# PSUM bank layout, matmul order and evacuation of the per-level score products in the bidirectional recurrence

A Trainium2 kernel in Tile, reviewed for correctness before it was run.

## The reference

~~~python
import jax, jax.numpy as jnp
from jax import lax
import numpy as np
D_MODEL = 1024
BATCH = 1
SEQ = 128
DEPTH = 1
DEC_BATCH = 1
DEC_SEQ = 512
PAST_LEN = 256
GRID_W = 64
WIN_H = 8
WIN_W = 16
HEAD_DIM = 64
A_HEADS = 8
A_WIDTH = A_HEADS * HEAD_DIM
R_HEADS = 4
R_KEY_DIM = 64
R_VAL_DIM = 64
R_WIDTH = R_HEADS * R_KEY_DIM
F_GROUPS = 4
F_GROUP_DIM = 64
F_WIDTH = F_GROUPS * F_GROUP_DIM
MIX_WIDTH = A_WIDTH + R_WIDTH + F_WIDTH
IN_COLS = 4 * A_WIDTH + 5 * R_WIDTH + 2 * F_WIDTH
CHUNK = 64
Q_BLOCK = 128
EPS = 1e-6
kernel_name = "hybrid_natten_hgrn2_fnet_diffusion_step"
def _rmsnorm(x, g):
    x32 = x.astype(jnp.float32)
    y = x32 * lax.rsqrt(jnp.mean(x32 * x32, axis=-1, keepdims=True) + EPS)
    return (y * g.astype(jnp.float32)).astype(x.dtype)
def _split_columns(p):
    sizes = [A_WIDTH] * 4 + [R_WIDTH] * 5 + [F_WIDTH] * 2
    out, start = [], 0
    for s in sizes:
        out.append(p[..., start:start + s])
        start += s
    return out
def _heads(t, n):
    return t.reshape(t.shape[:-1] + (n, t.shape[-1] // n))
def _context_attention(q, k, v):
    B, S, H, dh = q.shape
    nb = S // Q_BLOCK
    qb = q.reshape(B, nb, Q_BLOCK, H, dh).transpose(1, 0, 2, 3, 4)
    scale = dh ** -0.5
    def blk(qi):
        s = jnp.einsum('bqhd,bkhd->bhqk', qi, k).astype(jnp.float32) * scale
        p = jax.nn.softmax(s, axis=-1).astype(v.dtype)
        return jnp.einsum('bhqk,bkhd->bqhd', p, v)
    o = lax.map(blk, qb)
    return o.transpose(1, 0, 2, 3, 4).reshape(B, S, H, dh)
def _neighbourhood_attention(q, k, v, k_ctx, v_ctx, rpb):
    B, N, H, dh = q.shape
    rows = N // GRID_W
    kh = min(WIN_H, rows)
    qg = q.reshape(B, rows, GRID_W, H, dh)
    kg = k.reshape(B, rows, GRID_W, H, dh)
    vg = v.reshape(B, rows, GRID_W, H, dh)
    cols = jnp.arange(GRID_W)
    c0 = jnp.clip(cols - WIN_W // 2, 0, GRID_W - WIN_W)
    col_in = (cols[None, :] >= c0[:, None]) & (cols[None, :] < c0[:, None] + WIN_W)
    col_idx = jnp.clip(cols[None, :] - cols[:, None] + WIN_W - 1, 0, 2 * WIN_W - 2)
    scale = dh ** -0.5
    def one_row(r):
        r0 = jnp.clip(r - kh // 2, 0, rows - kh)
        q_r = lax.dynamic_index_in_dim(qg, r, axis=1, keepdims=False)
        k_r = lax.dynamic_slice_in_dim(kg, r0, kh, axis=1)
        v_r = lax.dynamic_slice_in_dim(vg, r0, kh, axis=1)
        row_idx = r0 + jnp.arange(kh) - r + WIN_H - 1
        bias = rpb[:, row_idx[:, None, None], col_idx[None]]
        s_lat = jnp.einsum('bqhd,bjkhd->bhqjk', q_r, k_r).astype(jnp.float32) * scale
        s_lat = s_lat + bias.transpose(0, 2, 1, 3)[None].astype(jnp.float32)
        s_lat = jnp.where(col_in[:, None, :], s_lat, -jnp.inf)
        s_ctx = jnp.einsum('bqhd,bphd->bhqp', q_r, k_ctx).astype(jnp.float32) * scale
        s = jnp.concatenate([s_lat.reshape(B, H, GRID_W, kh * GRID_W), s_ctx], axis=-1)
        p = jax.nn.softmax(s, axis=-1).astype(v.dtype)
        v_all = jnp.concatenate([v_r.reshape(B, kh * GRID_W, H, dh), v_ctx], axis=1)
        return jnp.einsum('bhqk,bkhd->bqhd', p, v_all)
    o = lax.map(one_row, jnp.arange(rows))
    return o.transpose(1, 0, 2, 3, 4).reshape(B, N, H, dh)
def _hgrn_gates(z, lb):
    log_f = jnp.logaddexp(jnp.log(lb), jnp.log1p(-lb) + jax.nn.log_sigmoid(z))
    k = (1.0 - lb) * jax.nn.sigmoid(-z)
    return log_f, k
def _hgrn_scan(q, k, v, log_f, s0):
    B, N, H, _ = q.shape
    nc = N // CHUNK
    def to_chunks(t):
        return t.reshape(B, nc, CHUNK, H, t.shape[-1]).transpose(1, 0, 3, 2, 4)
    causal = jnp.tril(jnp.ones((CHUNK, CHUNK), dtype=bool))
    def step(s, inp):
        qc, kc, vc, gc = inp
        G = jnp.cumsum(gc, axis=2)
        diff = G[:, :, :, None, :] - G[:, :, None, :, :]
        decay = jnp.exp(jnp.where(causal[:, :, None], diff, -jnp.inf))
        attn = jnp.einsum('bhtd,bhsd,bhtsd->bhts', qc, kc, decay)
        o = jnp.einsum('bhtd,bhde->bhte', qc * jnp.exp(G), s) + jnp.einsum('bhts,bhse->bhte', attn, vc)
        G_last = G[:, :, -1:, :]
        s_new = jnp.exp(G_last[:, :, 0, :])[..., None] * s + jnp.einsum(
            'bhsd,bhse->bhde', kc * jnp.exp(G_last - G), vc)
        return s_new, o
    s_fin, o = lax.scan(step, s0, (to_chunks(q), to_chunks(k), to_chunks(v), to_chunks(log_f)))
    o = o.transpose(1, 0, 3, 2, 4).reshape(B, N, H, v.shape[-1])
    return o, s_fin
def _hgrn_bidir(qr, zf, zb, ir, lb_f, lb_b, s0):
    f32 = jnp.float32
    q = jax.nn.silu(_heads(qr.astype(f32), R_HEADS))
    v = _heads(ir.astype(f32), R_HEADS)
    s0 = s0.astype(f32)
    lf_f, k_f = _hgrn_gates(_heads(zf.astype(f32), R_HEADS), lb_f.reshape(R_HEADS, R_KEY_DIM))
    lf_b, k_b = _hgrn_gates(_heads(zb.astype(f32), R_HEADS), lb_b.reshape(R_HEADS, R_KEY_DIM))
    flip = lambda t: t[:, ::-1]
    o_f, s_f = _hgrn_scan(q, k_f, v, lf_f, s0[:, 0])
    o_b, s_b = _hgrn_scan(flip(q), flip(k_b), flip(v), flip(lf_b), s0[:, 1])
    return o_f + flip(o_b), jnp.stack([s_f, s_b], axis=1)
def _fourier(u, w_f):
    B, N, _ = u.shape
    ug = u.astype(jnp.float32).reshape(B, N, F_GROUPS, F_GROUP_DIM)
    y = jnp.fft.fftn(ug, axes=(1, 3), norm='ortho').real.reshape(B, N, F_WIDTH).astype(u.dtype)
    return y @ w_f
def _trunk_layer(x, mod, g_pre, w_in, rpb, lb_f, lb_b, g_hgrn, w_fnet, w_out, g_post,
                 ctx_kv=None, ctx_state=None):
    shift, scale, gate = jnp.split(mod, 3, axis=-1)
    h = _rmsnorm(x, g_pre) * (1 + scale) + shift
    proj = h @ w_in
    qa, ka, va, ga, qr, zf, zb, ir, gr, uf, gf = _split_columns(proj)
    qa, ka, va = _heads(qa, A_HEADS), _heads(ka, A_HEADS), _heads(va, A_HEADS)
    B, N, _ = x.shape
    if ctx_kv is None:
        oa = _context_attention(qa, ka, va)
        s0 = jnp.zeros((B, 2, R_HEADS, R_KEY_DIM, R_VAL_DIM), jnp.float32)
    else:
        oa = _neighbourhood_attention(qa, ka, va, ctx_kv[0], ctx_kv[1], rpb)
        s0 = ctx_state
    o_r, s_fin = _hgrn_bidir(qr, zf, zb, ir, lb_f, lb_b, s0)
    o_r = _rmsnorm(o_r, g_hgrn.reshape(R_HEADS, R_VAL_DIM)).reshape(B, N, R_WIDTH).astype(x.dtype)
    o_f = _fourier(uf, w_fnet)
    mixed = jnp.concatenate([
        oa.reshape(B, N, A_WIDTH) * jax.nn.silu(ga),
        o_r * jax.nn.silu(gr),
        o_f * jax.nn.silu(gf)], axis=-1)
    out = mixed @ w_out
    x = x + gate * _rmsnorm(out, g_post)
    return x, ka, va, s_fin
def setup_inputs(seed: int = 0) -> dict:
    key = jax.random.key(seed)
    ks = jax.random.split(key, 17)
    nrm = jax.random.normal
    f32 = jnp.float32
    return {
        'x_prompt': nrm(ks[0], (BATCH, SEQ, D_MODEL), f32),
        'x_sample': nrm(ks[1], (DEC_BATCH, DEC_SEQ, D_MODEL), f32),
        'cache_attn_k': nrm(ks[2], (DEC_BATCH, DEPTH, PAST_LEN, A_HEADS, HEAD_DIM), f32),
        'cache_attn_v': nrm(ks[3], (DEC_BATCH, DEPTH, PAST_LEN, A_HEADS, HEAD_DIM), f32),
        'state_hgrn': 0.5 * nrm(ks[4], (DEC_BATCH, DEPTH, 2, R_HEADS, R_KEY_DIM, R_VAL_DIM), f32),
        'c': nrm(ks[5], (DEC_BATCH, D_MODEL), f32),
        'c_ctx': nrm(ks[6], (D_MODEL,), f32),
        'w_ada': 0.5 * D_MODEL ** -0.5 * nrm(ks[7], (DEPTH, D_MODEL, 3 * D_MODEL), f32),
        'b_ada': 0.02 * nrm(ks[8], (DEPTH, 3 * D_MODEL), f32),
        'g_pre': 1.0 + 0.02 * nrm(ks[9], (DEPTH, D_MODEL), f32),
        'w_in': D_MODEL ** -0.5 * nrm(ks[10], (DEPTH, D_MODEL, IN_COLS), f32),
        'rpb': 0.1 * nrm(ks[11], (DEPTH, A_HEADS, 2 * WIN_H - 1, 2 * WIN_W - 1), f32),
        'lb_logits': nrm(ks[12], (2, DEPTH, R_WIDTH), f32),
        'g_hgrn': 1.0 + 0.02 * nrm(ks[13], (DEPTH, R_WIDTH), f32),
        'w_fnet': F_WIDTH ** -0.5 * nrm(ks[14], (DEPTH, F_WIDTH, F_WIDTH), f32),
        'w_out': MIX_WIDTH ** -0.5 * nrm(ks[15], (DEPTH, MIX_WIDTH, D_MODEL), f32),
        'g_post': 1.0 + 0.02 * nrm(ks[16], (DEPTH, D_MODEL), f32),
    }
def reference(x_prompt, x_sample, cache_attn_k, cache_attn_v, state_hgrn, c, c_ctx,
              w_ada, b_ada, g_pre, w_in, rpb, lb_logits, g_hgrn, w_fnet, w_out, g_post):
    lb = jnp.cumsum(jax.nn.softmax(lb_logits.astype(jnp.float32), axis=1), axis=1)
    lb = jnp.maximum(lb - lb[:, :1], 0.0)
    yp, ys = x_prompt, x_sample
    new_k, new_v, new_s = [], [], []
    for l in range(DEPTH):
        params = (g_pre[l], w_in[l], rpb[l], lb[0, l], lb[1, l], g_hgrn[l], w_fnet[l], w_out[l], g_post[l])
        mod_ctx = jax.nn.silu(c_ctx) @ w_ada[l] + b_ada[l]
        yp, k_l, v_l, s_l = _trunk_layer(yp, mod_ctx, *params)
        new_k.append(k_l)
        new_v.append(v_l)
        new_s.append(s_l.astype(x_prompt.dtype))
        mod_lat = (jax.nn.silu(c) @ w_ada[l] + b_ada[l])[:, None, :]
        ys, _, _, _ = _trunk_layer(ys, mod_lat, *params,
                                   ctx_kv=(cache_attn_k[:, l], cache_attn_v[:, l]),
                                   ctx_state=state_hgrn[:, l])
    new_cache_k = jnp.stack(new_k, axis=1)
    new_cache_v = jnp.stack(new_v, axis=1)
    new_state_hgrn = jnp.stack(new_s, axis=1)
    return (yp, ys, new_cache_k, new_cache_v, new_state_hgrn)
_drawn_inputs = setup_inputs
def setup_inputs(seed=0):
    import zlib
    import numpy as np
    out = dict(_drawn_inputs(seed))
    spreads = {}
    factors = {'state_hgrn': 27.651,
     'g_pre': 2.856,
     'rpb': 8.0,
     'g_hgrn': 26.296,
     'g_post': 23.794,
     'cache_attn_k': 8.0,
     'cache_attn_v': 8.0}
    for name, (base, spread) in spreads.items():
        noise = np.random.default_rng([zlib.crc32(name.encode()), seed]).standard_normal(out[name].shape)
        drawn = base * np.exp(spread * noise) if base else spread * noise
        out[name] = __import__('jax').numpy.asarray(drawn.astype(out[name].dtype))
    for name, factor in factors.items():
        out[name] = (out[name] * factor).astype(out[name].dtype)
    return out
~~~

## The kernel before

This version passed the check below.

Parts that the change does not touch are left out, as marked.

~~~python
import numpy as np
from contextlib import ExitStack
import concourse.bass as bass
import concourse.tile as tile
from concourse import mybir
from concourse.masks import make_identity
from concourse._compat import with_exitstack
F32 = mybir.dt.float32
F32R = mybir.dt.float32r
U32 = mybir.dt.uint32
ACT = mybir.ActivationFunctionType
ALU = mybir.AluOpType
AX = mybir.AxisListType
PSUM = bass.MemoryType.PSUM
P = 128
D = 1024
KT = 8
NT = 640
EPS = 1e-6
LEVELS = [1, 2, 4, 8, 16, 32, 64]
BLOCKS = ["zf0", "zf1", "zb0", "qr0", "zb1", "qr1", "ir0", "ir1", "gr0", "gr1", "va0", "qa0", "ka0", "ga0", "gf0", "va1",
          "qa1", "ka1", "ga1", "gf1", "va2", "qa2", "ka2", "ga2", "ga3", "va3", "qa3", "ka3", "uf0", "uf1"]
TOKENS = ("ir",)
WB = {"raw": 2, "hi": 3, "lo": 3, "t": 18, "pe": 2, "o": 4, "cf": 3, "pb": 5, "pf": 3, "s": 8, "m": 4, "row": 2, "tbl": 1, "pT": 8, "vs": 2, "kc": 4}
RAW = ["vs", "pT", "pT", "pT"] * 4
EARLY = 3
FILL = "zb0 qr0 zb1 qr1 ir0 P0 P1 ga0 P2 gr0 gr1 ga1 P3 gf0 gf1 uf0 F0 ga2 ga3"
WG = 18
AHEAD = 2
LAT = {"row": 0.5, "h": 4.5, "lvl": 3.6, "z": 3.0, "pd": 4.5, "evac": 1.2, "kt": 1.2, "st": 3.0, "norm": 3.5,
       "prep": 5.0, "sm": 4.0, "pT": 1.6, "mx": 2.0}
IN_ORDER = False
TCKW = {"schedule_with_timeline_sim": True}
class Order:
    def __init__(self):
        self.now, self.streams, self.events = 0.0, [], {}
    def add(self, gen):
        self.streams.append([gen, self.now])
    def set(self, name, lat):
        self.events[name] = self.now + lat
    def until(self, t):
        return max(0.0, t - self.now)
    def run(self):
        while self.streams:
# ... lines 45 to 47 left out
            times = [s[1] for s in self.streams if not isinstance(s[1], str)]
            self.now = max(self.now, min(times))
            s = next(s for s in self.streams if not isinstance(s[1], str) and s[1] <= self.now)
            try:
                y = next(s[0])
            except StopIteration:
                self.streams.remove(s)
                continue
            s[1] = y if isinstance(y, str) else self.now + (y or 0.0)
@with_exitstack
def mixer_kernel(ctx: ExitStack, tc: tile.TileContext, A, O):
    nc = tc.nc
    sc, ve, gp, te, sy = nc.scalar, nc.vector, nc.gpsimd, nc.tensor, nc.sync
    cp = ctx.enter_context(tc.tile_pool(name="cp", bufs=1))
    big = ctx.enter_context(tc.tile_pool(name="big", bufs=1))
    wp = ctx.enter_context(tc.tile_pool(name="wp", bufs=1))
    tp = ctx.enter_context(tc.tile_pool(name="tp", bufs=WB["t"]))
    sp = ctx.enter_context(tc.tile_pool(name="sp", bufs=WB["s"]))
    ps = ctx.enter_context(tc.tile_pool(name="ps", bufs=8, space=PSUM))
    od = Order()
    NE, QE, KE, CE = ve, gp, gp, gp
# ... lines 69 to 72 left out
    def T(cols=NT, dt=F32, tag=""):
        return tp.tile([P, NT], dt, tag="t", name=nm("t" + tag))[:, :cols]
    def PE_():
        return tp.tile([P, 512], F32, tag="pe", name=nm("pe"), bufs=WB["pe"])
    def S(cols):
        if cols <= 16:
            return sp.tile([P, 16], F32, tag="s", name=nm("s"))[:, :cols]
        return sp.tile([P, 320], F32, tag="m", name=nm("m"), bufs=WB["m"])[:, :cols]
    def C():
        return sp.tile([P, 256], F32, tag="cf", name=nm("cf"), bufs=WB["cf"])
    def PB(tag="b"):
        return ps.tile([P, 512], F32, tag=tag, name=nm("pb"), bufs=WB["p" + tag])
    last_tr = [None]
    def mm(out, lhsT, rhs, start=True, stop=True):
        n, m = rhs.free_size(), lhsT.free_size()
        od.now += 1e-3 * (n * 0.4167 * 4 if rhs.dtype == F32 else max(n * 0.4167, m * 0.83)) + 2e-3
        return te.matmul(out, lhsT, rhs, start=start, stop=stop).ins
    def follow(chain, ins):
        if chain:
            tc.add_manual_dep(ins, chain[-1].name, mybir.DependencyInfo(mybir.DependencyClass.NoSync,
                                                                        mybir.DependencyReason.DATA), reason="turns")
        chain.append(ins)
    def tr(out, src):
        od.now += 0.107
        last_tr[0] = te.transpose(out, src, ident).ins
    def split(src, hi, lo, hi_eng=None, lo_eng=None):
        (sc.copy if hi_eng is None else hi_eng.tensor_copy)(hi, src)
        (ve if lo_eng is None else lo_eng).tensor_sub(lo, src, hi.bitcast(F32))
    ident = cp.tile([P, P], F32, tag="ident", name="ident")
    make_identity(nc, ident)
    def const(name, shape, dt=F32, dma=gp.dma_start):
        t = cp.tile([P, *shape], dt, tag=name, name=name)
# ... lines 105 to 112 left out
    RS = [slice(0, 64), slice(64, 128)]
    eps = cp.tile([P, 1], F32, tag="eps", name="eps")
# ... lines 115 to 130 left out
    def load_raw(src, tag, shape=(KT, P)):
        t = (tp if tag == "vs" else wp).tile([P, *shape], F32, tag=tag, name=nm(tag), bufs=WB[tag])
        with tc.issue_after(wdma[-1]) if wdma else ExitStack():
            wdma.append(sy.dma_start(t, src).ins)
        return t
    def split_w(raw, lo_eng=None, shape=(KT, P), tags=("hi", "lo")):
        hi, lo = [wp.tile([P, *shape], F32R, tag=t, name=nm(t), bufs=WB[t]) for t in tags]
        split(raw, hi, lo, lo_eng=lo_eng)
        return hi, lo
    def load_w(src, lo_eng=None, shape=(KT, P), tags=("raw", "hi", "lo")):
        return split_w(load_raw(src, tags[0], shape), lo_eng, shape, tags[1:])
    def load(t, src):
        with tc.issue_after(wdma[-1]) if wdma else ExitStack():
            sy.dma_start(t, src)
    def mod_cols(out, w):
        t = od.now
        for k in range(KT):
            o = out[32 * (k % 4):32 * (k % 4) + 32, :]
            mm(o, csil[:, k, :], w[:, k, :], start=(k < 4), stop=(k >= 4))
        od.now = t + 0.45
    shift, G, rstd = const("shift", [KT, 2]), const("G", [KT, 2]), const("rstd", [5])
    hT = [big.tile([P, KT, NT], F32R, tag=f"hT{j}", name=f"hT{j}") for j in range(2)]
    xa, xb = [T(tag="xa") for _ in range(5)], [T(384, tag="xb") for _ in range(5)]
    def xcols(i, k):
        return (xa[i] if k < 5 else xb[i])[:, k % 5 * P:k % 5 * P + P]
    zf_w, zf_acc = [], [[PB("f"), PB("f")], [PB("f"), PB()]]
    def mm3(out, w, k, u, first, last):
        for a, (ww, hh) in enumerate(((w[0], 0), (w[0], 1), (w[1], 0))):
            mm(out, ww[:, k, :], hT[hh][:, k, 320 * u:320 * u + 320], start=(first and a == 0), stop=(last and a == 2))
    HF = (slice(0, 320), slice(320, 640))
    def load_x():
# ... lines 162 to 174 left out
    def modulated(k, pm):
        h, px = T(), PB()
        for i in range(1, 5):
            tr(px[:, (i - 1) * P:i * P], xcols(i, k))
# ... lines 179 to 181 left out
        ve.tensor_copy(hT[0][:, k, :], h)
        (ve if k % 2 else gp).tensor_sub(hT[1][:, k, :], h, hT[0][:, k, :].bitcast(F32))
        od.set(f"h{k}", LAT["h"])
    def start_stream():
        load_x()
        raws, zraw = [], []
        def loads(k):
            for u in range(2):
                raws.append(load_raw(A["wss"][2 * k + u], RAW[2 * k + u]))
            if k < 2:
                zraw.append(load_raw(A["win"][k], "raw"))
        for k in range(EARLY):
            loads(k)
        scale_x()
        od.now = 11.0
        for k in range(KT):
            if k + EARLY < KT:
                loads(k + EARLY)
            row = sp.tile([P, 256], F32, tag="AC", name=nm("row"), bufs=2)
            pm = PB()
            for u in range(2):
                mod_cols(pm[:, u * P:(u + 1) * P], raws[2 * k + u])
# ... lines 204 to 207 left out
            for u in range(2):
                mm(pt[:, u * 2:u * 2 + 2], row[:, u * P:(u + 1) * P], sel[:, :, 0:1].rearrange("p a b -> p (a b)"))
            ve.tensor_scalar(G[:, k, :], pt[:, 0:2], bss[:, k, 0:1], 1.0, op0=ALU.add, op1=ALU.add)
            ve.tensor_scalar_mul(G[:, k, :], G[:, k, :], gpre[:, k:k + 1])
            ve.tensor_scalar_add(shift[:, k, :], pt[:, 2:4], bss[:, k, 1:2])
            modulated(k, pm)
            if k < 2:
                zf_w.append(split_w(zraw[k]))
            if k == 1:
                od.set("zw", 0.0)
            yield max(0.0, 13.5 + 2.7 * (k + 1) - od.now)
    def zf_stream():
        yield "zw"
# ... lines 221 to 224 left out
                    mm3(zf_acc[p][u][:, 0:320], zf_w[p], k, u, k == 0, k == KT - 1)
                yield 0
        for p in range(2):
            for u in range(2):
                gate(p, 0, zf_acc[p][u][:, 0:320], u)
        od.set("zf", 0.0)
    od.add(start_stream())
    od.add(zf_stream())
    def block(name, use, lo_eng=gp):
        w = load_w(A["win"][BLOCKS.index(name)], lo_eng)
        for u in range(2):
            acc = PB("bf"[u] if name == "zb0" else "f")[:, 0:320]
            for k in range(KT):
                if name == "zb0" and u == 0 and f"h{k}" not in od.events:
                    yield f"h{k}"
                mm3(acc, w, k, u, k == 0, k == KT - 1)
                if k % 2 and k < KT - 1:
                    yield 0
            use(acc, u)
            if u == 1:
                od.set(f"block{nb[0]}", 0.0)
                nb[0] += 1
            yield 0
    fg = [[None, None], [None, None]]
    kg = [[None, None], [None, None]]
    qg, vr = [None, None], [None, None]
    def gate(p, d, z, u):
        if u == 0:
            fg[p][d], kg[p][d] = T(), T()
        f, k = fg[p][d], kg[p][d]
        sc.activation(f[:, HF[u]], z, ACT.Sigmoid)
        sc.activation(k[:, HF[u]], z, ACT.Sigmoid, scale=-1.0)
        if u == 1:
            ve.tensor_scalar(f, f, lb1[:, p, d:d + 1], lb[:, p, d:d + 1], op0=ALU.mult, op1=ALU.add)
            gp.tensor_scalar(k, k, lb1[:, p, d:d + 1], 0.0, op0=ALU.mult, op1=ALU.add)
    def twice_silu(out, z):
        sc.activation(out, z, ACT.Tanh, scale=0.5)
        ve.scalar_tensor_tensor(out, out, 1.0, z, op0=ALU.add, op1=ALU.mult)
    def query(p, z, u):
        if u == 0:
            qg[p] = T()
        twice_silu(qg[p][:, HF[u]], z)
        if u == 1:
            od.set(f"z{p}", LAT["z"])
    def by_token(src):
        pt = PB(), PB("f")
        for i in range(5):
            tr(pt[i // 4][:, i % 4 * P:i % 4 * P + P], src[:, i * P:(i + 1) * P])
        return [(slice(4 * j, 4 + j), pt[j][:, 0:(4, 1)[j] * P].rearrange("p (i e) -> p i e", e=P)) for j in range(2)]
    def token_blocks(name, use, tokens, lo_eng=gp):
        w = [load_w(A["win"][BLOCKS.index(name) + j], lo_eng) for j in range(2)]
        w = [[t.rearrange("p a b -> p (a b)").rearrange("p (k e) -> p k e", e=256) for t in ww] for ww in w]
        for i0, n in ((0, 2), (2, 2), (4, 1)):
            acc = PB("f")[:, 0:256 * n].rearrange("p (i e) -> p i e", e=256)
            for i in range(n):
                for k in range(KT):
                    for a, (hh, part) in enumerate(((0, 0), (1, 0), (0, 1))):
                        mm(acc[:, i, :], tokens(hT[hh][:, k, :], i0 + i), w[k // 4][part][:, k % 4, :],
                           start=(k == 0 and a == 0), stop=(k == KT - 1 and a == 2))
                    if k % 2 and k < KT - 1:
                        yield 0
            use(acc, i0, n)
            yield 0
        for _ in range(2):
            od.set(f"block{nb[0]}", 0.0)
            nb[0] += 1
    def value_blocks():
        for p in range(2):
            vr[p] = T().rearrange("p (i e) -> p i e", e=P)
        def use(z, i0, n):
            for p in range(2):
                sc.copy(vr[p][:, i0:i0 + n, :], z[:, :, p * P:(p + 1) * P])
        yield from token_blocks("ir0", use, lambda t, i: t[:, i * P:(i + 1) * P], ve)
        od.set("v", 1.0)
    mx, branch = [None] * 8, [None] * 8
    def mixed(j, gate=None, result=None):
        if gate is not None:
            mx[j] = gate
        if result is not None:
            branch[j] = result
        if mx[j] is not None and branch[j] is not None:
            branch[j](mx[j])
            od.set(f"m{j}", LAT["mx"])
    late = {}
    def late_consts():
        yield "zf"
        late["masks"] = sp.tile([P, 8, P], U32, tag="masks", name="masks", bufs=1)
        load(late["masks"], A["masks"])
        late["st"] = const("st", [2, 2, 64], F32, load)
        late["ghg"] = const("ghg", [2], F32, load)
        late["bones"] = const("bones", [2], F32, load)
    def halves(t, h):
        v = t.rearrange("p (n two h) -> p n two h", two=2, h=h)
        return v[:, :, 0, :], v[:, :, 1, :]
    def evens(t):
        v = t.rearrange("p (n two) -> p n two", two=2)
        return v[:, :, 0], v[:, :, 1]
    def bc(t, h):
        return t.unsqueeze(2).to_broadcast([P, t.shape[1], h])
    def recurrence(p):
        yield f"z{p}"
        Tf, Tb = fg[p]
        kf, kb = kg[p]
        q = qg[p]
        qf, qb, qk = T(), T(), T()
        ve.scalar_tensor_tensor(qf, q, 0.5, Tf, op0=ALU.mult, op1=ALU.mult)
        ve.scalar_tensor_tensor(qb, q, 0.5, Tb, op0=ALU.mult, op1=ALU.mult)
        gp.tensor_add(qk, kf, kb)
        gp.tensor_mul(qk, qk, q)
        AL = wp.tile([P, 2, 4, P], F32, tag="pT", name=nm("AL"), bufs=WB["pT"])
        AC = sp.tile([P, 2, P], F32, tag="AC", name=nm("AC"), bufs=2)
        def unit(i, hh):
            return AC[:, hh, :] if i == 4 else AL[:, hh, i, :]
        def level(KB, QB, li):
            mk = late["masks"][:, li, :].unsqueeze(1)
            for i0, i1 in ((0, 4), (4, 5)):
                pa = [PB(), PB()]
                t, chain = od.now, []
                for i in range(i0, i1):
                    for hh in (1, 0):
                        ins = mm(pa[hh][:, (i - i0) * P:(i - i0 + 1) * P], KB[RS[hh], i * P:(i + 1) * P],
                                 QB[RS[hh], i * P:(i + 1) * P])
                        follow(chain, ins)
                od.now = 0.5 * (t + od.now)
                for hh in range(2):
                    out = AL[:, hh] if i0 == 0 else AC[:, hh:hh + 1, :]
                    src = pa[hh][:, :(i1 - i0) * P].rearrange("p (a t) -> p a t", t=P)
                    if li == 0:
                        sc.copy(out, src)
                    else:
                        ve.copy_predicated(out, mk.to_broadcast([P, i1 - i0, P]), src)
        for li, h in enumerate(LEVELS):
            QB, KB = T(), T()
            QB1, QB2 = halves(QB, h)
            KB1, KB2 = halves(KB, h)
            qf1, qf2 = halves(qf, h)
            qb1, qb2 = halves(qb, h)
            kf1, kf2 = halves(kf, h)
            kb1, kb2 = halves(kb, h)
            sc.copy(QB1, qb1)
            sc.copy(QB2, qf2)
            sc.copy(KB1, kf1)
            sc.copy(KB2, kb2)
            f1, f2 = evens(Tf)
            b1, b2 = evens(Tb)
            ve.tensor_mul(qf2, qf2, bc(f1, h))
            ve.tensor_mul(qb1, qb1, bc(b2, h))
            gp.tensor_mul(kf1, kf1, bc(f2, h))
            gp.tensor_mul(kb2, kb2, bc(b1, h))
            if li == 0:
                Tf, Tb = S(320), S(320)
            else:
                Tf, Tb = f1, b1
            ve.tensor_mul(Tf, f1, f2)
            ve.tensor_mul(Tb, b1, b2)
            yield (LAT["lvl"] if li else 2.5)
            level(KB, QB, li)
        pd = PB()
        for i in range(5):
            mm(pd[:, 2 * i:2 * i + 2], qk[:, i * P:(i + 1) * P], late["bones"])
        dg = S(10)
        ve.tensor_scalar_mul(dg, pd[:, 0:10], 0.5)
        dv = dg.rearrange("p (i h) -> p h i", h=2)
        mk = late["masks"][:, 7, :].unsqueeze(1)
        for hh in range(2):
            ve.copy_predicated(AL[:, hh], mk.to_broadcast([P, 4, P]), dv[:, hh, 0:4].unsqueeze(2).to_broadcast([P, 4, P]))
            ve.copy_predicated(AC[:, hh:hh + 1, :], mk.to_broadcast([P, 1, P]),
                               dv[:, hh, 4:5].unsqueeze(2).to_broadcast([P, 1, P]))
        yield 2.0
        yield "v"
        order = [[1, 2, 3, 4], [4, 3, 2, 1]]
        kt = [T(512), T(512)]
        for d in range(2):
            pk = PB()
            for a, i in enumerate([0] + order[d][:3]):
                tr(pk[:, a * P:(a + 1) * P], (kf, kb)[d][:, i * P:(i + 1) * P])
            sc.copy(kt[d], pk)
        yield LAT["kt"]
        Sst = [[None] * 5, [None] * 5]
        for d in range(2):
            Td = (Tf, Tb)[d]
            pst = PB()
            for a, i in enumerate([0] + order[d][:3]):
                mm(pst[:, a * P:(a + 1) * P], kt[d][:, a * P:(a + 1) * P], vr[p][:, i, :])
            fin = sp.tile([P, 64], F32, tag="fin", name=nm("fin"), bufs=2)
            for hh in range(2):
                ve.tensor_copy(fin[RS[hh], :], pst[RS[hh], 64 * hh:64 * hh + 64])
            sy.dma_start(O["o_st"][d, p], fin)
            sall = T(512)
            gp.memset(sall, 0.0)
            for a, i in enumerate(order[d]):
                for hh in range(2):
                    r = RS[hh]
                    cdst = slice(a * P + 64 * hh, a * P + 64 * hh + 64)
                    if a == 0:
                        gp.tensor_copy(sall[r, cdst], late["st"][r, p, d, :])
                    else:
                        ip = order[d][a - 1]
                        cs = slice((a - 1) * P + 64 * hh, (a - 1) * P + 64 * hh + 64)
                        ve.scalar_tensor_tensor(sall[r, cdst], sall[r, cs], Td[r, ip:ip + 1], pst[r, cdst],
                                                op0=ALU.mult, op1=ALU.add)
                Sst[d][i] = sall[:, a * P:(a + 1) * P]
        yield LAT["st"]
        po = PB(), PB()
        for i in range(5):
            o = po[i // 4][:, i % 4 * P:i % 4 * P + P]
            if i > 0:
                mm(o, qf[:, i * P:(i + 1) * P], Sst[0][i], start=True, stop=False)
                mm(o, qb[:, i * P:(i + 1) * P], Sst[1][i], start=False, stop=False)
            for hh in range(2):
                mm(o[:, 64 * hh:64 * hh + 64], unit(i, hh), vr[p][:, i, 64 * hh:64 * hh + 64], start=(i == 0), stop=(i == 0 or hh == 1))
        os_, sq, ss = T(), T(), S(10)
        sc.copy(os_[:, 0:512], po[0])
        sc.copy(os_[:, 512:NT], po[1][:, 0:P])
        gp.tensor_mul(sq, os_, os_)
        ve.reduce_sum(ss, sq.rearrange("p (a e) -> p a e", e=64), axis=AX.X)
        rsqrt_mean(ss, 64)
        ve.tensor_mul(os_.rearrange("p (a e) -> p a e", e=64), os_.rearrange("p (a e) -> p a e", e=64), bc(ss, 64))
        yield LAT["norm"]
        def result(g):
            gv = g.rearrange("p (i e) -> p i e", e=P)
            for sl, src in by_token(os_):
                ve.tensor_mul(gv[:, sl, :], src, gv[:, sl, :])
        mixed(4 + p, result=result)
        yield 0
    GATE = {"gr": 4, "ga": 0, "gf": 6}
    def gate_block(name):
        j = GATE[name[:2]] + int(name[2])
        g = T(tag="g")
        def use(z, u):
            twice_silu(g[:, HF[u]], z)
            if u == 0:
                return
            if j in (4, 5):
                ve.tensor_scalar(g, g, late["ghg"][:, j - 4:j - 3], 0.5, op0=ALU.mult, op1=ALU.mult)
            mixed(j, gate=g)
        yield from block(name, use)
    att = [None] * 4
    def attention_blocks(p):
        tbl = sp.tile([P, 2, 2, 256], F32, tag="tbl", name=nm("tbl"), bufs=WB["tbl"])
        kf, kcf = T(tag="k"), C()
        vcf = C().rearrange("p (j e) -> p j e", e=P)
        load(kcf, A["kc"][p])
        load(vcf, A["vc"][:, :, p * P:(p + 1) * P])
        load(tbl, A["tbl"][p])
        vT, q = T(), T(tag="q")
        qs = [T(tag="qs", dt=F32R) for _ in range(2)]
        ks = [T(tag="ks", dt=F32R) for _ in range(2)]
        kcs = [sp.tile([P, 256], F32R, tag="kc", name=nm("kc"), bufs=WB["kc"]) for _ in range(2)]
        vs = tp.tile([P, 2, 7, P], F32R, tag="vs", name=nm("vs"), bufs=WB["vs"])
        att[p] = (tbl, qs, ks, kcs, vs)
        RW = slice(0, 3), slice(3, 8)
        def latent(z, u):
            return z[:, P * (1 - u):].rearrange("p (r c) -> p r c", c=64)
        def use_v(z, u):
            if u == 0:
                sc.copy(vT[:, 0:P], z[:, 0:P])
                sy.dma_start(O["o_v"][p], vT[:, 0:P])
            sc.copy(vT[:, P:NT].rearrange("p (j r c) -> p j r c", j=4, c=16)[:, :, RW[u], :],
                    latent(z, u).rearrange("p r (j c) -> p j r c", c=16))
        def use_q(z, u):
# ... lines 486 to 510 left out
        for hh in range(2):
            for sl, src in vp + [(slice(5, 7), vcf)]:
                split(src[:, :, RS[hh]], vs[:, hh, sl, RS[hh]], vs[:, hh, sl, RS[1 - hh]])
        split(kcf, *kcs, ve, CE)
        yield 0
        yield from q_gen
        yield from block(f"ka{p}", use_k)
    def attention(p):
        yield f"a{p}"
        tbl, qs, ks, kcs, vs = att[p]
        def scores(outs, qt, keys, chain):
            cols, t = slice(qt * P, (qt + 1) * P), od.now
            for n, (a, b) in enumerate(((0, 0), (0, 1), (1, 0))):
                for hh in (1, 0):
                    follow(chain, mm(outs[hh], qs[a][RS[hh], cols], keys(b)[RS[hh]], start=(n == 0), stop=(n == 2)))
            od.now = 0.5 * (t + od.now)
        os_ = tp.tile([P, NT], F32, tag="o", name=nm("o"), bufs=WB["o"])
        def softmax_context():
            pss, pes = [PB(), PB()], []
            scores([t[:, 0:P] for t in pss], 0, lambda b: ks[b][:, 0:P], [])
            for hh in range(2):
# ... lines 532 to 536 left out
                NE.tensor_scalar(pe[:, :P], pe[:, :P], m[:, 2:3], 0.5, op0=ALU.mult, op1=ALU.mult)
                pes.append(pe)
            return pes
        def latent_keys(b, qt):
# ... lines 541 to 543 left out
        def softmax_latent(qt):
            pss, pes, chain = [PB(), PB()], [], []
            scores([t[:, 256:512] for t in pss], 1 + qt, lambda b: kcs[b], chain)
            scores([t[:, 0:256] for t in pss], 1 + qt, lambda b: latent_keys(b, qt), chain)
            for hh in range(2):
                m, pe, sb, ss = S(4), PE_(), S(256), pss[hh]
# ... lines 550 to 557 left out
                NE.tensor_scalar(pe, pe, m[:, 2:3], 0.5, op0=ALU.mult, op1=ALU.mult)
                pes.append(pe)
            return pes
        def evac(out, src, r, o):
            sc.copy(out, src[o, :])
            ve.tensor_add(out, src[r, :], out)
        def context_rest(hh, pe):
            r, o = RS[hh], RS[1 - hh]
            ptr = PB()
            tr(ptr[:, 0:P], pe[:, 0:P])
            pc = [sp.tile([P, P], F32R, tag="pc", name=nm("pc"), bufs=2) for _ in range(2)]
            split(ptr[:, 0:P], pc[0], pc[1])
            tr_c = last_tr[0]
            yield LAT["pT"]
            last_tr[0] = tr_c
            for a in range(2):
                mm(ptr[:, P:2 * P], vs[:, hh, 0, :], pc[a], start=(a == 0), stop=(a == 1))
            evac(os_[r, 0:P], ptr[:, P:2 * P], r, o)
        def transposes(qt, pe, pT):
            ptr = PB()
            for g in range(4):
                gd = 1 - g if (qt == 1 and g < 2) else g
                tr(ptr[:, gd * P:(gd + 1) * P], pe[:, g * P:(g + 1) * P])
            for b in range(2):
                split(ptr[:, b * 256:b * 256 + 256].rearrange("p (g t) -> p g t", t=P),
                      pT[b][0][:, :, qt, :], pT[b][1][:, :, qt, :])
        def weighted(hh, pT):
            r, o = RS[hh], RS[1 - hh]
            po = PB()
            n = 0
            for kt_ in (5, 6, 1, 2, 3, 4):
                for a in range(2):
                    if kt_ >= 5:
                        out, mv = po, pT[1][a][:, kt_ - 5, :, :].rearrange("p q t -> p (q t)")
                    elif kt_ == 1:
                        out, mv = po.rearrange("p (q t) -> p q t", t=P)[:, 0:4:3, :], pT[0][a][:, 0, 0:4:3, :]
                    else:
                        j = kt_ - 2
                        out = po[:, j * P:(j + 2) * P]
                        mv = pT[0][a][:, (1, 0, 1)[j], j:j + 2, :].rearrange("p q t -> p (q t)")
                    mm(out, vs[:, hh, kt_, :], mv, start=(n == 0), stop=(n == 11))
                    n += 1
            evac(os_[r, P:NT], po, r, o)
        pTs = [None, None]
        pend, done = [], []
        def finish_unit(u):
# ... lines 604 to 606 left out
            for hh in range(2):
                if qt == 4:
                    yield from context_rest(hh, pes[hh])
                else:
                    if qt == 0:
                        pTs[hh] = [[wp.tile([P, 2, 4, P], F32R, tag="pT", name=nm("pT"), bufs=WB["pT"])
                                    for _ in range(2)] for _ in range(2)]
                    transposes(qt, pes[hh], pTs[hh])
                    yield 0
            done.append(last_tr[0])
        for n, qt in enumerate((0, 1, 2, 3, 4)):
            with tc.issue_after(done[n - AHEAD]) if n >= AHEAD else ExitStack():
                pes = softmax_context() if qt == 4 else softmax_latent(qt)
            pend.append((qt, pes, od.now + LAT["sm"]))
            yield 0
            if len(pend) == AHEAD:
                yield from finish_unit(pend.pop(0))
                yield 0
# ... lines 625 to 642 left out
    def fourier_blocks():
        cs64 = sp.tile([P, 2, P], F32, tag="cs", name=nm("cs"), bufs=1)
# ... lines 645 to 650 left out
        for g in range(2):
            WCS[g] = [T(512, dt=F32R) for _ in range(2)]
            pw = PB("f")
            for a in range(2):
                mm(pw[:, a * 256:(a + 1) * 256], cs64[:, a, :], wfi[:, g * 256:(g + 1) * 256])
            sc.mul(WCS[g][0], pw, 0.5)
            ve.scalar_tensor_tensor(WCS[g][1], pw, 0.5, WCS[g][0].bitcast(F32), op0=ALU.mult, op1=ALU.subtract)
        yield LAT["evac"]
    def fourier():
        Z = [None] * 5
        for i in range(5):
            pz = PB("f")
            for g in range(2):
                for a, (au, aw) in enumerate(((0, 0), (0, 1), (1, 0))):
                    mm(pz, uT[g][au][:, i * P:(i + 1) * P], WCS[g][aw], start=(g == 0 and a == 0), stop=(g == 1 and a == 2))
            Z[i] = T(512)
            sc.copy(Z[i], pz)
            yield 0
        for a in range(2):
# ... lines 670 to 676 left out
        H = [None] * 4
# ... lines 678 to 686 left out
        for u in range(2):
            pf = PB("f"), PB("f")
            for j in (4, 1, 3, 2, 0):
                src = Z[0] if j == 4 else H[j]
                for a in range(2):
                    mm(pf[j // 4][:, j % 4 * P:j % 4 * P + P], src[:, a * 256 + u * P:a * 256 + (u + 1) * P], dft[a][:, j * P:(j + 1) * P],
                       start=(a == 0), stop=(a == 1))
            def result(t, pf=pf):
# ... lines 695 to 700 left out
    def gate_vectors():
        selr = cp.tile([P, 2, P], F32R, tag="selr", name="selr")
        gp.tensor_copy(selr, sel)
        for q in range(8):
# ... lines 705 to 707 left out
            if q % 4 == 0:
# ... lines 709 to 711 left out
                if True:
                    if q == 0:
                        gc = sp.tile([P, 2, 512], F32, tag="masks", name="gc", bufs=1)
                    gg[0][hf], gg[1][hf] = gc[:, hf, :], T(512)
                else:
                    gg[0][hf], gg[1][hf] = T(512), T(512)
            if q % 2 == 0:
                rows = [sp.tile([P, 256], F32R, tag="AC", name=nm("row"), bufs=2) for _ in range(2)]
            pm, es = PB("f"), slice(q % 2 * P, q % 2 * P + P)
            mod_cols(pm[:, 0:P], w)
            split(pm[:, 0:P], *[t[:, es] for t in rows])
            if q % 2 == 0:
                continue
            yield 1.0
            pg, cs = PB("f"), slice(q % 4 * P - P, q % 4 * P + P)
            for d in range(2):
                for a in range(2):
                    mm(pg[:, d * 256:d * 256 + 256], selr[:, d, :], rows[a], start=(a == 0), stop=(a == 1))
            for d in range(2):
                g = gg[d][hf][:, cs]
# ... lines 732 to 735 left out
    def out_mm(po, w, i, k, first, last):
        for a, (pw, hh) in enumerate(((0, 0), (0, 1), (1, 0))):
            mm(po, mh[k][hh][:, i * P:(i + 1) * P], w[pw], start=(first and a == 0), stop=(last and a == 2))
    def out_units(hf, late):
        units = {}
        for kk in (2, 0, 1, 3):
            w = load_w(A["wout"][hf, kk], shape=(2, 512), tags=("raw", "pT", "pT") if kk in late else ("raw", "hi", "lo"))
            for j in range(2):
                units[2 * kk + j] = (w[0][:, j, :], w[1][:, j, :])
        return units
    pos = [[None, None] for _ in range(5)]
    def out_first():
        for k in kord[:2]:
            t = tp.tile([P, 2, NT], F32R, tag="vs", name=nm("mh"), bufs=WB["vs"])
            mh[k] = [t[:, j, :] for j in range(2)]
        mh[kord[2]] = [tp.tile([P, NT], F32R, tag="o", name=nm("mh"), bufs=WB["o"]) for _ in range(2)]
        rest = [big.tile([P, KT, NT], F32R, tag=f"hT{j}", name=f"mh{j}") for j in range(2)]
        for k in kord[3:]:
            mh[k] = [t[:, k, :] for t in rest]
        units = out_units(0, (3,))
        banks = [PB() for _ in range(4)]
        for n, k in enumerate(kord):
            yield f"m{k}"
            split(mx[k], *mh[k], *((None, gp) if k in (4, 5, 0, 1) else ()))
            yield 1.8
            for i in range(4):
                out_mm(banks[i], units[k], i, k, n == 0, n == KT - 1)
                yield 0
        banks.append(PB("b" if WB["pb"] > 4 else "f"))
        for n, k in enumerate(kord):
            out_mm(banks[4], units[k], 4, k, n == 0, n == KT - 1)
# ... lines 767 to 769 left out
    def out_second():
# ... lines 771 to 775 left out
        for i in range(5):
            w = 512 if i < 4 else 256
            ssb, r = S(4), S(1)
            pieces = [(pos[i][0], 0, slice(0, 512))]
            y = [T(512), T(512)]
            def piece(j):
                po, u, cs = pieces[j]
                sc.activation(T(512)[:, cs], po[:, 0:cs.stop - cs.start], ACT.Square, accum_out=ssb[:, j:j + 1])
                if j == 1:
                    ve.tensor_add(r, ssb[:, 0:1], ssb[:, 1:2])
                elif j == 2:
                    ve.tensor_add(r, r, ssb[:, 2:3])
                if cs.stop == 512 and u == 1:
# ... lines 789 to 791 left out
            for c in range(0, 512, w):
                po, cs = PB("f"), slice(c, c + w)
                pieces.append((po, 1, cs))
                for n, k in enumerate(kord):
                    out_mm(po[:, 0:w], [t[:, cs] for t in units[k]], i, k, n == 0, n == KT - 1)
                piece(len(pieces) - 1)
            ve.reciprocal(r, r)
            for po, u, cs in pieces:
# ... lines 800 to 803 left out
    def fill():
        yield "h4"
        for step in FILL.split():
# ... lines 807 to 810 left out
            if n == "zb":
                yield from block(step, lambda z, u: gate(p, 1, z, u), ve)
            elif n == "qr":
                yield from block(step, lambda z, u: query(p, z, u), ve)
            elif n == "ir":
                yield from value_blocks()
            elif n[0] == "P":
                yield from attention_blocks(p)
            elif n[0] == "m":
                yield step
            elif n == "uf":
                yield from fourier_blocks()
            elif n == "F0":
                od.streams.insert(0, [fourier(), od.now])
            else:
                yield from gate_block(step)
        yield from out_first()
# ... lines 828 to 840 left out
def pe_in_order(tc):
    prev = None
    for ins in tc.nc.cur_bb.bb.instructions:
        if ins.engine == mybir.EngineType.PE:
            if prev is not None:
                tc.add_manual_dep(ins, prev.name, mybir.DependencyInfo(mybir.DependencyClass.NoSync,
                                                                       mybir.DependencyReason.DATA), reason="order")
            prev = ins
def _consts():
    f = np.float32
# ... lines 851 to 867 left out
    masks[:, 7] = np.eye(P, dtype=np.uint32)
    for li, h in enumerate(LEVELS):
        masks[:, li] = ((sx >= h) & (sx < 2 * h)).astype(np.uint32)
    sel = np.zeros((P, 2, P))
    for w in range(2):
# ... lines 873 to 875 left out
def _bias_index():
# ... lines 877 to 879 left out
    for t in range(2):
        if t == 0:
            qc = 8 + np.arange(16)
            kcol = np.stack([np.arange(16), 16 + np.arange(16)])
        else:
            qc = np.concatenate([56 + np.arange(8), np.arange(8)])
            kcol = np.stack([np.arange(16), 48 + np.arange(16)])
        qr_ = np.repeat(np.arange(8), 16)
        qc_ = np.tile(qc, 8)
        kr_ = np.tile(np.repeat(np.arange(8), 16), 2)
        kc_ = np.concatenate([np.tile(kcol[0], 8), np.tile(kcol[1], 8)])
# ... lines 891 to 895 left out
def _blocks(w, cols):
    return w[:, cols].reshape(KT, P, len(cols)).transpose(1, 0, 2)
def prepare(inp):
    inp = {k: np.asarray(v) for k, v in inp.items()}
# ... lines 900 to 932 left out
_OUTS = {"o_y": (NT, D), "o_k": (4, P, P), "o_v": (4, P, P), "o_st": (2, 2, P, 64)}
# ... lines 934 to 939 left out
def kernel(**inputs):
# ... lines 941 to 944 left out
    A = {k: nc.dram_tensor(k, v.shape, mybir.dt.from_np(v.dtype), kind="ExternalInput").ap() for k, v in arrays.items()}
    O = {k: nc.dram_tensor(k, s, F32, kind="ExternalOutput").ap() for k, s in _OUTS.items()}
# ... lines 947 to 951 left out
~~~

## The change

Each level of the recurrence forms ten 64-row key/query products. The new form packs the two products of the fifth token chunk into one PSUM bank, so a level uses three banks instead of four and, before the last level, evacuates in three operations instead of four. All ten products go in one ordered chain that alternates between the upper and lower array halves. At the last level the selected region is exactly the two off-diagonal 64x64 blocks, so plain ScalarE copies replace the predicated VectorE copies.

~~~diff
--- before.py
+++ after.py
@@ -336,24 +336,24 @@
         def unit(i, hh):
             return AC[:, hh, :] if i == 4 else AL[:, hh, i, :]
         def level(KB, QB, li):
             mk = late["masks"][:, li, :].unsqueeze(1)
-            for i0, i1 in ((0, 4), (4, 5)):
-                pa = [PB(), PB()]
-                t, chain = od.now, []
-                for i in range(i0, i1):
-                    for hh in (1, 0):
-                        ins = mm(pa[hh][:, (i - i0) * P:(i - i0 + 1) * P], KB[RS[hh], i * P:(i + 1) * P],
-                                 QB[RS[hh], i * P:(i + 1) * P])
-                        follow(chain, ins)
-                od.now = 0.5 * (t + od.now)
-                for hh in range(2):
-                    out = AL[:, hh] if i0 == 0 else AC[:, hh:hh + 1, :]
-                    src = pa[hh][:, :(i1 - i0) * P].rearrange("p (a t) -> p a t", t=P)
-                    if li == 0:
-                        sc.copy(out, src)
-                    else:
-                        ve.copy_predicated(out, mk.to_broadcast([P, i1 - i0, P]), src)
+            pl, pc = [PB(), PB()], PB()
+            t, chain = od.now, []
+            for hh, i in [(1, 4), (0, 0), (1, 0), (0, 1), (1, 1), (0, 2), (1, 2), (0, 3), (1, 3), (0, 4)]:
+                out = pc[:, hh * P:(hh + 1) * P] if i == 4 else pl[hh][:, i * P:(i + 1) * P]
+                follow(chain, mm(out, KB[RS[hh], i * P:(i + 1) * P], QB[RS[hh], i * P:(i + 1) * P]))
+            od.now = 0.5 * (t + od.now)
+            outs = [(AL[:, hh], pl[hh].rearrange("p (a t) -> p a t", t=P)) for hh in range(2)]
+            outs.append((AC, pc[:, 0:2 * P].rearrange("p (a t) -> p a t", t=P)))
+            for out, src in outs:
+                if li == 0:
+                    sc.copy(out, src)
+                elif li == len(LEVELS) - 1:
+                    for a, b in ((0, 1), (1, 0)):
+                        sc.copy(out[RS[a]][:, :, RS[b]], src[RS[a]][:, :, RS[b]])
+                else:
+                    ve.copy_predicated(out, mk.to_broadcast([P, out.shape[1], P]), src)
         for li, h in enumerate(LEVELS):
             QB, KB = T(), T()
             QB1, QB2 = halves(QB, h)
             KB1, KB2 = halves(KB, h)
~~~

## The check

The check is the build for the chip, then a run in the instruction-level simulator with its race detector on. The run must end, and the outputs must be finite and agree with the reference within bounds. The ways it can end:

A. it passes
B. a data race: two accesses to the same memory (SBUF, PSUM or DRAM) that nothing orders, a PSUM bank conflict among them
C. a semaphore race: a wait that different increments can meet, or an increment or clear that is not ordered with a wait and can change what the wait sees
D. deadlock or hang: instructions wait on each other for ever, whether the build finds the cycle, the simulator stops, or the run times out
E. NaN or inf turns up in an output or on the way
F. wrong values: finite, but they differ from the reference by more than the check allows
G. a read of memory that was never written or still holds another tile's data, or an access out of bounds
H. the build refuses the kernel: no space, an operand or instruction that the hardware rules do not allow, or a check of the builder such as low-precision accumulation
I. the chip stops the program with an error

## The review, before the run

**Two row halves into one bank.** This place deserves the least trust. Before, `pa[hh]` kept the `hh=0` products (rows 0-63) and the `hh=1` products (rows 64-127) in separate banks. Now `pc[:, hh * P:(hh + 1) * P]` takes a product from each half. The Trainium skill's PSUM page says that simultaneous writes from different row tiles into one bank and quadrant collide.

The order list puts `(1, 4)` first and `(0, 4)` last, with eight matmuls between them. `follow(chain, ...)` links each matmul to the one before it on the tensor engine. Four later products, `(1,0)` to `(1,3)`, use the same upper rows as `(1,4)`. The skill's TensorE page says matmuls start and finish in program order, so `(1,4)` has drained well before `(0,4)` starts. What remains is that a detector could object to the pairing regardless of distance.

**Written bits in `pc`.** Both products use `start=True`, so `(0,4)` clears the bank's bits over the columns of `(1,4)`. Only bits are cleared, not data, and neither product is accumulated onto later. The old code already put four such matmuls side by side in one bank.

**Readers against writers.** The reader of `pc` covers columns 0:256, so it depends on both writes. The readers of `pl[hh]` cover all 512 columns, which the four products `i=0..3` fill. Columns 256:512 of `pc` are never read.

**Bank count.** Tag `b` has 5 slots. A level now holds 3 at once, where it held 2. No yield lies inside `level`, so two recurrences do not hold level banks together in trace order. Tiles of this tag visibly held across yields:
- `ptr` in `context_rest`: one bank.
- `zb0`'s first accumulator and `zf_acc[1][1]`: both finish before `qr0`, hence before `z0` releases a recurrence.
- `out_first`: four banks, after the whole fill list. With four held, the old two-bank level would not have fitted the remaining slot either, so the levels must already precede it.

The estimated clock is unchanged: the same ten matmuls are charged and halved, once instead of in two parts. The interleaving of streams therefore stays as before. Three plus one fits five, with one slot spare for anything in the omitted lines. First writes come in the order `pc`, `pl[0]`, `pl[1]`, and every dependency points backward, so no cycle appears.

**Last level.** The mask is `(sx >= h) & (sx < 2 * h)` with `h=64`. The definition of `sx` is omitted, but `halves` pairs adjacent blocks of `h`, which fits the XOR of key and query positions. For a 128-token chunk this selects rows 0-63 with columns 64-127, and the reverse. `out[RS[a]][:, :, RS[b]]` for `(0,1)` and `(1,0)` names exactly those blocks, with the same partitions on both sides. A ScalarE copy of fp32 to fp32 leaves the values alone. The diagonal blocks keep the results of lower levels.

**Initialisation of `AL` and `AC`.** At `li == 0` each is copied whole. `AC` is `[P, 2, P]` and `pc[:, 0:2 * P]` becomes `[P, 2, P]` with `a = hh`, which matches `unit(4, hh)`. Later levels overwrite the off-diagonal entries that their masks select and mask 7 overwrites the diagonal, as before.

**Engine ordering.** The last level's ScalarE writes follow VectorE predicated writes to the same tiles, and the diagonal `copy_predicated` follows on VectorE. Tile tracks both dependencies. No instruction reads two PSUM tensors.

**Build.** `AC` is passed as a tile rather than a slice. Other code passes tiles to `sc.copy`, and `kcs[b][RS[hh]]` indexes a tile with one slice. `out.shape[1]` on a tile is the only new attribute use, and it should give 2. Start partitions are 0 and 64. The mask broadcast to `[P, 2, P]` is legal by the same pattern as `[P, 4, P]`.

**Numerics.** The same products reach the same cells, with no new arithmetic.

Chances: A 0.84, B 0.07, C 0.01, D 0.03, E 0.005, F 0.02, G 0.01, H 0.01, I 0.005.

Forecast: A

## The result

The version failed with a data race.

~~~text
PsumBankConflict: PSUM bank conflict (core 0): PE WRITE(pb_119_841) and the earlier PE WRITE(pb_119_841) both use PSUM bank 4, partitions 0-31, and nothing orders them: the earlier instruction is PE instruction #427 and engine PE is only synchronized with PE instructions through #400. PSUM collision: two Tensor Engine matmuls from different row tiles (stationary operands at SBUF partitions 64 and 0, tiling mode 64x128) write the same PSUM bank quadrant (partitions 0-127 and 0-127) without ordering. The PE array runs different row tiles of one tiling mode concurrently; on trn2 this is NRT error 1004 (PSUM_COLLISION) at 4 or more fp32 columns per matmul and silently wrong sums at 1-2 columns. Order the two with a semaphore wait, or put them on different banks. (neuron-cc's scheduler fences such pairs, in a pass concourse does not run; Tile serializes the accesses to each PSUM bank.)
Prior Instruction I-842 :  PE Matmult wait:S[Activation_49]>=57 out=[dt.float32@pb_119_841_set+128:[[512, 128], [1, 128]]] in=[dt.float32@t_112_796_set+41472:[[640, 64], [1, 128]], dt.float32@t_113_797_set+41472:[[640, 64], [1, 128]]] start_tensor_calc=True stop_tensor_calc=True tile_size=(64, 128) tile_position=(64, 0) 
Current Instruction I-851 :  PE Matmult out=[dt.float32@pb_119_841_set:[[512, 128], [1, 128]]] in=[dt.float32@t_112_796_set+512:[[640, 64], [1, 128]], dt.float32@t_113_797_set+512:[[640, 64], [1, 128]]] start_tensor_calc=True stop_tensor_calc=True tile_size=(64, 128) tile_position=(0, 0)  update:S[PE_49]++1
~~~

## The repair

A later version passed the same check. Against the failing version:

~~~diff
--- before.py
+++ after.py
@@ -331,34 +331,36 @@
         ve.scalar_tensor_tensor(qb, q, 0.5, Tb, op0=ALU.mult, op1=ALU.mult)
         gp.tensor_add(qk, kf, kb)
         gp.tensor_mul(qk, qk, q)
         AL = wp.tile([P, 2, 4, P], F32, tag="pT", name=nm("AL"), bufs=WB["pT"])
         AC = sp.tile([P, 2, P], F32, tag="AC", name=nm("AC"), bufs=2)
         def unit(i, hh):
             return AC[:, hh, :] if i == 4 else AL[:, hh, i, :]
         def level(KB, QB, li):
             mk = late["masks"][:, li, :].unsqueeze(1)
-            pl, pc = [PB(), PB()], PB()
+            pa = [PB() for _ in range(4)]
             t, chain = od.now, []
-            for hh, i in [(1, 4), (0, 0), (1, 0), (0, 1), (1, 1), (0, 2), (1, 2), (0, 3), (1, 3), (0, 4)]:
-                out = pc[:, hh * P:(hh + 1) * P] if i == 4 else pl[hh][:, i * P:(i + 1) * P]
-                follow(chain, mm(out, KB[RS[hh], i * P:(i + 1) * P], QB[RS[hh], i * P:(i + 1) * P]))
+            for i in range(5):
+                for hh in (1, 0):
+                    out = pa[i // 4 * 2 + hh][:, i % 4 * P:i % 4 * P + P]
+                    follow(chain, mm(out, KB[RS[hh], i * P:(i + 1) * P], QB[RS[hh], i * P:(i + 1) * P]))
             od.now = 0.5 * (t + od.now)
-            outs = [(AL[:, hh], pl[hh].rearrange("p (a t) -> p a t", t=P)) for hh in range(2)]
-            outs.append((AC, pc[:, 0:2 * P].rearrange("p (a t) -> p a t", t=P)))
-            for out, src in outs:
-                if li == 0:
-                    sc.copy(out, src)
-                elif li == len(LEVELS) - 1:
-                    for a, b in ((0, 1), (1, 0)):
-                        sc.copy(out[RS[a]][:, :, RS[b]], src[RS[a]][:, :, RS[b]])
-                else:
-                    ve.copy_predicated(out, mk.to_broadcast([P, out.shape[1], P]), src)
+            for j, n in ((0, 4), (1, 1)):
+                for hh in range(2):
+                    out = AL[:, hh] if j == 0 else AC[:, hh:hh + 1, :]
+                    src = pa[2 * j + hh][:, :n * P].rearrange("p (a t) -> p a t", t=P)
+                    if li == 0:
+                        sc.copy(out, src)
+                    elif li == len(LEVELS) - 1:
+                        for a, b in ((0, 1), (1, 0)):
+                            sc.copy(out[RS[a]][:, :, RS[b]], src[RS[a]][:, :, RS[b]])
+                    else:
+                        ve.copy_predicated(out, mk.to_broadcast([P, n, P]), src)
         for li, h in enumerate(LEVELS):
             QB, KB = T(), T()
             QB1, QB2 = halves(QB, h)
             KB1, KB2 = halves(KB, h)
             qf1, qf2 = halves(qf, h)
             qb1, qb2 = halves(qb, h)
             kf1, kf2 = halves(kf, h)
             kb1, kb2 = halves(kb, h)
             sc.copy(QB1, qb1)
~~~

## Why

**The fault.** Two lines cause it: `pl, pc = [PB(), PB()], PB()` and `out = pc[:, hh * P:(hh + 1) * P] if i == 4 else pl[hh][:, i * P:(i + 1) * P]`. They send both fifth-chunk products, `hh=0` and `hh=1`, into the one bank `pc`.

The stationary operand is `KB[RS[hh], ...]`, with 64 rows starting at partition 0 or 64. The two products therefore run in different row tiles of the array, `tile_position=(0, 0)` and `tile_position=(64, 0)`. Each has 128 output rows, so both write all four quadrants of that bank. Their columns are disjoint, but a collision goes by bank and quadrant.

**Matching the message to the code.** The prior instruction, I-842, writes at offset +128, which is `hh * P` with `hh=1`. Its input offset 41472 is 64 × 640 + 512, that is row 64 and column 4 × 128. It is `(1, 4)`, the first entry of the order list. The current instruction, I-851, writes at offset 0 from input offset 512, row 0 and column 4 × 128. It is `(0, 4)`, the last entry. Their numbers differ by nine, which is the list's eight matmuls in between plus one.

**Why nothing orders them.** Both are PE instructions, and `follow` links them with `mybir.DependencyClass.NoSync`. That fixes the order of issue and adds no semaphore wait. I-851 is printed with no wait. Whatever PE had waited on by then vouched for PE only through #400, while `(1, 4)` is #427. Between these two row tiles the detector takes neither program order nor the eight matmuls in between as synchronisation.

Before the change, each bank of a level held one row tile only. `pa[hh]` was indexed by half, and a separate pair of banks served `i = 4`. Several matmuls side by side in one bank were accepted because they came from the same row tile.

**The repair.** The lines that remove the fault are `pa = [PB() for _ in range(4)]` and `out = pa[i // 4 * 2 + hh][:, i % 4 * P:i % 4 * P + P]`. Chunks 0 to 3 go to banks 0 and 1, and chunk 4 to banks 2 and 3, with `hh` choosing inside each pair. No bank is written by both row tiles within a level, so the pair to be ordered no longer exists. This cures the cause and does not merely quiet the check: it is one of the two remedies the message offers.

The evacuation loop over `((0, 4), (1, 1))` and `AC[:, hh:hh + 1, :]` follows from splitting the bank again. The new matmul order is not what removes the conflict, since with separate banks either order leaves one row tile per bank. The last-level `sc.copy` pairs were kept and passed, so they had no part in it. Four level banks of tag `b` also passed.

**Not settled.** The message does not say which level or which recurrence was running. The same pairing occurs in every call of `level`. The message says Tile serialises accesses to each PSUM bank, yet no wait was emitted here; nothing shown says why. Keeping one bank and adding a semaphore wait before `(0, 4)` is the message's other remedy, not run.

## On a chip

The hazard class is real: the Trainium skill's PSUM page reports that unordered writes from different row tiles of one tiling mode into one bank and quadrant raise error 1004 at four or more fp32 columns, and these write 128. Harm from this particular order is doubtful, because the skill's TensorE page has matmuls start and finish in program order and four later products reuse the upper rows before `(0, 4)` starts. No run on a chip is shown, so that distance is an inference and not a guarantee.

## The review in hindsight

The review picked out the right two writes as the least trusted place, then closed the suspicion with "so `(1,4)` has drained well before `(0,4)` starts". That is an argument about timing, while the check asks for ordering. `follow` says `DependencyClass.NoSync`, so the chain it relied on carries no wait.

The next sentence, "a detector could object to the pairing regardless of distance", stated what happened, and still B got only 0.07. The review did not ask whether Tile puts a semaphore wait between the two writes, and the only edges the code itself adds between them are NoSync, so the suspicion should have stayed open.

The old code gave a further sign. `level` and `scores` both keep one bank per `hh`, and the change dropped that rule for one bank.

The remark that four such matmuls already sat side by side in a bank is true, but those four shared a row tile. It answers the written-bits question and not this one. The findings on the last-level copies agree with the passing version, which keeps them.

## What to carry to other kernels

When products are packed into fewer PSUM banks, list for each bank the start partition of every stationary operand that writes it. Two different row tiles of one tiling mode in one bank and quadrant need a semaphore wait or an explicit drain between them, or separate banks, even when their columns are disjoint. For such a pair, issue order, a NoSync edge or several matmuls in between does not count as ordering for the race detector.
